# A change to a kernel

A Trainium2 kernel in raw Bass. Each change is traced through the code before it is run; then its result is given, and at the end why.

## The inputs

From the reference program:

~~~python
D_MODEL = 2048
BATCH = 1
SEQ = 256
DEPTH = 2
GRID_W = 64
CTX_LEN = 256
ROPE_THETA = 10000.0
Q_BLOCK = 128
LN_EPS = 1e-6
RMS_EPS = 1e-6
A_HEADS = 8
A_Q_LORA = 768
A_KV_LORA = 512
A_NOPE = 128
A_ROPE = 64
A_V = 128
A_SCALE = (A_NOPE + A_ROPE) ** -0.5
B_HEADS = 8
B_KV_HEADS = 2
B_GROUP = B_HEADS // B_KV_HEADS
B_HEAD_DIM = 128
B_SCALE = B_HEAD_DIM ** -0.5
A_WIDTH = A_HEADS * A_V
B_WIDTH = B_HEADS * B_HEAD_DIM
ATTN_WIDTH = A_WIDTH + B_WIDTH
ATTN_IN = A_Q_LORA + A_KV_LORA + A_ROPE + B_WIDTH + 2 * B_KV_HEADS * B_HEAD_DIM + ATTN_WIDTH
C_EXPAND = 2
C_WIDTH = C_EXPAND * D_MODEL
C_GROUPS = 16
C_GROUP_DIM = C_WIDTH // C_GROUPS
N_EVEN = (DEPTH + 1) // 2
N_ODD = DEPTH // 2
DEEPNORM_ALPHA = (2.0 * DEPTH) ** 0.25
DEEPNORM_BETA = (8.0 * DEPTH) ** -0.25
DEPTH_2 = 1
CHUNK = 64
D_MIX = D_MODEL
D_CONV = D_MIX // 2
D_SSM = D_MIX - D_CONV
CONV_WIDTH = 31
SSM_GROUP = 16
SSM_GROUPS = D_SSM // SSM_GROUP
SSM_STATE = 64
N_MEM = 256
MEM_HEADS = 4
EPS = 1e-6
def setup_inputs(seed=0):
    out = dict(first_inputs(seed))
    for name, value in second_inputs(seed + 1).items():
        if name != "x":
            out[name + "_2"] = value
    return out
def setup_inputs(seed=0):
    import zlib
    import numpy as np
    out = dict(_drawn_inputs(seed))
    spreads = {}
    factors = {'ctx': 7.685,
     'c_ctx': 4.068,
     'ada_b': 8.0,
     'ln_b': 3.04,
     'wq_b': 7.668,
     'q_lora_norm': 8.0,
     'kv_lora_norm': 8.0,
     'wkv_b': 3.464,
     'q_norm_b': 8.0,
     'k_norm_b': 8.0,
     'conv_ln_b_2': 4.048,
     'ssm_lam_re_2': 64.0,
     'norm_mem_g_2': 8.0,
     'mem_norm_g_2': 6.256,
     'norm_ffn_g_2': 8.0,
     'peer_w_q_2': 2.935,
     'peer_keys_2': 2.911,
     'peer_u_2': 3.246,
     'peer_v_2': 2.948}
    for name, (base, spread) in spreads.items():
        noise = np.random.default_rng([zlib.crc32(name.encode()), seed]).standard_normal(out[name].shape)
        drawn = base * np.exp(spread * noise) if base else spread * noise
        out[name] = __import__('jax').numpy.asarray(drawn.astype(out[name].dtype))
    for name, factor in factors.items():
        out[name] = (out[name] * factor).astype(out[name].dtype)
    return out
~~~

## The kernel

This version passes the check below. Parts that the changes do not touch are left out, as marked.

~~~python
from contextlib import ExitStack
import numpy as np
import concourse.bass as bass
from concourse import mybir
F32 = mybir.dt.float32
F32R = mybir.dt.float32r
U32 = mybir.dt.uint32
ACT = mybir.ActivationFunctionType
ALU = mybir.AluOpType
AX_X = mybir.AxisListType.X
P = 128
D = 2048
KD = D // P
SEQ = 256
# ... lines 15 to 17 left out
Q_LORA, KV_LORA, ROPE_A, HEADS, HD = 768, 512, 64, 8, 128
KV_HEADS = 2
A_SCALE = (HD + ROPE_A) ** -0.5
B_SCALE = HD ** -0.5
C_WIDTH, C_GROUPS, C_DIM = 4096, 16, 256
D_CONV, TAPS = 1024, 31
# ... lines 24 to 26 left out
PH_TILES = 2
# ... lines 28 to 38 left out
for _name, _w in [("cvec", 32), ("ada_b0", 48), ("ada_b1", 48), ("q_lora", 6), ("kv_lora", 4), ("mix_g", 16),
                  ("conv_b", 8), ("conv_ln_g", 8), ("conv_ln_b", 8), ("grp_conv", 8), ("grp_ssm", 8),
# ... lines 41 to 48 left out
    def wait(self, *marks):
        for m in marks:
            if m is None:
                continue
            if isinstance(m, list):
                self.wait(*m)
                continue
            sem, value = m
            if self.seen.get(sem.name, 0) < value:
                self.eng.wait_ge(sem, value)
                self.seen[sem.name] = value
    def done(self, ins):
        self.count += 1
        ins.then_inc(self.sem, 1)
        return (self.sem, self.count)
    def last(self):
        return (self.sem, self.count) if self.count else None
# ... lines 66 to 68 left out
    def done(self, ins):
        self.count += 16
        ins.then_inc(self.sem, 16)
        return (self.sem, self.count)
class Banks:
    def __init__(self, banks):
        self.banks, self.free, self.at = banks, [None] * len(banks), 0
    def take(self):
        i = self.at
        self.at = (i + 1) % len(self.banks)
        return i
class Core:
    def __init__(self, nc, ctx):
        self.nc, self.ctx = nc, ctx
        self.PE = Engine(nc.tensor, self.sem("pe_done"))
        self.V = Engine(nc.vector, self.sem("dve_done"))
        self.A = Engine(nc.scalar, self.sem("act_done"))
        self.G = Engine(nc.gpsimd, self.sem("pool_done"))
        self.S = Engine(nc.sync, self.sem("sp_done"))
# ... lines 88 to 93 left out
        self.arena = self.sb("arena", [P, ARENA])
# ... lines 95 to 102 left out
        self.aux = Banks([self.ps(f"aux{i}") for i in range(4)])
        self.flip = 0
        self.background = []
        self.steps = 1
        self.owed = 0.0
    def step(self, n=None):
        if n is None:
            self.owed += self.steps
            n = int(self.owed)
            self.owed -= n
            if not n:
                return
        left = n or -1
        while self.background and left:
            if next(self.background[0], None) is None:
                self.background.pop(0)
            else:
                left -= 1
# ... lines 121 to 126 left out
    def at(self, first, *shape):
        n = 1
        for s in shape:
            n *= s
        assert first + n <= ARENA, (first, shape)
        ap = self.arena[:, first:first + n]
        if len(shape) == 2:
            return ap.rearrange("p (a b) -> p a b", a=shape[0])
        if len(shape) == 3:
            return ap.rearrange("p (a b c) -> p a b c", a=shape[0], b=shape[1])
        return ap
# ... lines 138 to 149 left out
    def barrier(self, pool=False):
        engines = (self.PE, self.V, self.A) + ((self.G,) if pool else ())
# ... lines 152 to 175 left out
    def evac(self, dst, src, ready, scale=None, bias=None, same=False):
        if not same:
            self.flip ^= 1
        if self.flip:
            self.V.wait(ready)
            if scale is None:
                return self.V.done(self.nc.vector.tensor_copy(dst, src))
            if bias is None:
                return self.V.done(self.nc.vector.tensor_scalar(dst, src, scale, None, ALU.mult))
            return self.V.done(self.nc.vector.tensor_scalar(dst, src, scale, bias, ALU.mult, ALU.add))
        self.A.wait(ready)
        if scale is None:
            return self.A.done(self.nc.scalar.copy(dst, src))
        if bias is None:
            return self.A.done(self.nc.scalar.activation(dst, src, ACT.Identity, scale=scale))
        return self.A.done(self.nc.scalar.activation(dst, src, ACT.Identity, bias=bias, scale=scale))
    def linear_rows(self, W, n0, n1, lhs, tiles, lhs_ready, evac, kc=8):
        nc, PE = self.nc, self.PE
        K = W.shape[0] // P
        PE.wait(lhs_ready)
        for n in range(n0, n1, 512):
            w = min(512, n1 - n)
            ids = [self.lin.take() for _ in tiles]
            for i in ids:
                PE.wait(self.lin.free[i])
            for c in range(0, K, kc):
# ... lines 202 to 204 left out
                for i, t in zip(ids, tiles):
# ... lines 206 to 212 left out
                self.step()
    def linear_cols(self, W, n0, n1, rhs, R, rhs_ready, evac, kc=8):
        nc, PE = self.nc, self.PE
# ... lines 216 to 218 left out
        for n in range(n0, n1, 512):
# ... lines 220 to 224 left out
            for c in range(0, K, kc):
# ... lines 226 to 242 left out
                self.step()
    def turn(self, src, dst, nk, nt, ready, gain=None, shift=None):
        nc, PE = self.nc, self.PE
        PE.wait(ready)
        kk = max(1, 4 // nt)
        for k0 in range(0, nk, kk):
            i = self.aux.take()
            PE.wait(self.aux.free[i])
            ks = range(k0, min(nk, k0 + kk))
# ... lines 252 to 266 left out
    def parts(self, x, hi, lo, ready):
        nc, V, A = self.nc, self.V, self.A
        A.wait(ready)
        marks = []
        for o in range(0, x.shape[1], 1024):
# ... lines 272 to 274 left out
            marks.append(V.done(nc.vector.tensor_tensor(lo[:, s], x[:, s], hi[:, s].bitcast(F32), ALU.subtract)))
        return marks
    def turn_parts(self, src, x, hi, lo, ready, gain=None, shift=None):
        marks = []
        for k0 in range(0, KD, 4):
            m = self.turn(lambda k, t: src(k0 + k, t), lambda k: x[:, (k0 + k) * SEQ:(k0 + k + 1) * SEQ], 4, NT, ready[k0 // 4],
# ... lines 281 to 285 left out
    def weight_parts(self, W, n0, n1, kc):
        nc, V, A = self.nc, self.V, self.A
        for n in range(n0, n1, 512):
            w = min(512, n1 - n)
            for c in range(0, W.shape[0] // P, kc):
                wt, arrived, slot = self.load(
                    W[c * P:(c + kc) * P, n:n + w].rearrange("(k p) n -> p k n", p=P), kc, w)
                for g in range(0, kc, PARTS_K):
# ... lines 294 to 299 left out
                    m = V.done(nc.vector.tensor_tensor(lo, wt[:, g:g + PARTS_K, :], hi.bitcast(F32), ALU.subtract))
                    if g + PARTS_K == kc:
                        self.release(slot, m)
                        self.step()
                    yield n, w, c + g, hi, lo, m, q
    def ahead(self, items):
        made = []
        for item in items:
            made.append(item)
            if len(made) == PARTS_BUFS:
                yield made.pop(0)
        yield from made
    def split_rows(self, W, n0, n1, lhs, x_marks, evac, kc=8):
        nc, PE = self.nc, self.PE
# ... lines 314 to 331 left out
        nc, PE = self.nc, self.PE
# ... lines 333 to 355 left out
    def rstd(self, dst, src, ready, mul, tmp):
        nc, V, A = self.nc, self.V, self.A
        v, s = tmp
        V.wait(ready)
        m = V.done(nc.vector.tensor_scalar(v, src, mul, EPS, ALU.mult, ALU.add))
        A.wait(m)
        m = A.done(nc.scalar.activation(s, v, ACT.Sqrt))
        V.wait(m)
        V.wait(V.done(nc.vector.reciprocal(dst, s)))
        V.wait(V.done(nc.vector.tensor_tensor(s, dst, dst, ALU.mult)))
        V.wait(V.done(nc.vector.tensor_tensor(s, s, v, ALU.mult)))
        V.wait(V.done(nc.vector.tensor_scalar(s, s, -0.5, 1.5, ALU.mult, ALU.add)))
        m = V.done(nc.vector.tensor_tensor(dst, dst, s, ALU.mult))
        V.wait(m)
        return m
    def row_moments(self):
        nc, V = self.nc, self.V
# ... lines 373 to 375 left out
        self.rstd(self.st[:, 0:NT], self.mv[:, :, 1], m, 1.0, (self.st[:, 8:8 + NT], self.st[:, 16:16 + NT]))
    def layer_norm_rows(self, src, dst, ready):
        nc, V = self.nc, self.V
        V.wait(ready)
# ... lines 380 to 387 left out
        return self.apply_blocks(
            lambda t, s: nc.vector.tensor_scalar(dst(t)[:, s], src(t)[:, s], self.mv[:, t, 0:1], self.st[:, t:t + 1],
                                                 ALU.subtract, ALU.mult),
            lambda t, s: nc.scalar.activation(dst(t)[:, s], src(t)[:, s], ACT.Identity, bias=self.st[:, 40:41],
                                              scale=self.st[:, t:t + 1]))
# ... lines 393 to 398 left out
    def squares(self, t, n, x, ready):
        self.A.wait(ready, self.A.last())
        return self.A.done(self.nc.scalar.activation(self.junk[:, :], x, ACT.Square,
                                                     accum_out=self.sq[:, t, n // 512:n // 512 + 1]))
    def rms_rows(self, src, dst, ready, known=False, tiles=range(NT)):
        nc, V, A = self.nc, self.V, self.A
        if not known:
            for t in tiles:
                for n in range(0, D, 512):
                    self.squares(t, n, src(t)[:, n:n + 512], ready)
        V.wait(A.last())
        t0, t1 = tiles[0], tiles[-1] + 1
        m = V.done(nc.vector.tensor_reduce(self.st[:, 24 + t0:24 + t1], self.sq[:, t0:t1, :], AX_X, ALU.add))
        self.rstd(self.st[:, t0:t1], self.st[:, 24 + t0:24 + t1], m, 1.0 / D,
# ... lines 413 to 416 left out
        return self.apply_blocks(
            lambda t, s: nc.vector.tensor_scalar(dst(t)[:, s], src(t)[:, s], self.st[:, t:t + 1], None, ALU.mult),
            lambda t, s: nc.scalar.activation(dst(t)[:, s], src(t)[:, s], ACT.Identity, scale=self.st[:, t:t + 1]))
    def spread_column(self, col, dst, ready):
        nc, PE, V = self.nc, self.PE, self.V
        for b in range(4):
            i = self.aux.take()
            V.wait(ready, PE.last())
            for j in range(4):
                m = V.done(nc.vector.tensor_scalar(self.diag[:, j, :], self.ident[:, :],
                                                   col[:, b * 4 + j:b * 4 + j + 1], None, ALU.mult))
# ... lines 428 to 435 left out
    def col(self, name, j=None):
        a, w = COLS[name]
        return self.colpack[:, a:a + w] if j is None else self.colpack[:, a + j:a + j + 1]
def constants(c, I):
# ... lines 440 to 458 left out
    for e in (c.PE, c.V, c.A, c.G):
        e.wait(m)
def softmax_rows(c, psum, ready, scale, prob, n, tmp):
    nc, V, A = c.nc, c.V, c.A
    V.wait(ready)
    V.wait(V.done(nc.vector.tensor_reduce(tmp[:, 0:1], psum, AX_X, ALU.max)))
    m = V.done(nc.vector.tensor_scalar(tmp[:, 1:2], tmp[:, 0:1], -scale, None, ALU.mult))
    A.wait(m)
    m = A.done(nc.scalar.activation(prob, psum, ACT.Exp, bias=tmp[:, 1:2], scale=scale, accum_out=tmp[:, 2:3]))
    V.wait(m)
    V.wait(V.done(nc.vector.reciprocal(tmp[:, 3:4], tmp[:, 2:3])))
    return V.done(nc.vector.tensor_scalar(prob, prob, tmp[:, 3:4], None, ALU.mult)), m
def modulation(c, I, layer, blocks, who):
    nc, PE, V = c.nc, c.PE, c.V
    W = I["ada_w"][layer]
    reduced = None
    for n in blocks:
        for ch in range(2):
# ... lines 477 to 479 left out
            for k in range(8):
                if k == 4:
                    yield True
# ... lines 483 to 494 left out
            yield True
# ... lines 496 to 504 left out
        c.m_mod = V.done(nc.vector.tensor_tensor(
            c.mod[:, layer, j:j + 4, 0:who], c.aux.banks[i][:, 0:4 * who].rearrange("p (a b) -> p a b", b=who),
            c.col("ada_b%d" % layer)[:, j:j + 4].unsqueeze(2).broadcast_to([P, 4, who]), ALU.add))
# ... lines 508 to 511 left out
        c.aux.free[i] = [c.m_mod]
        yield True
def attention_input(c, I, name, w):
# ... lines 515 to 517 left out
    yield True
    c.A.wait(c.m_mod)
    for k0 in range(0, KD, 4):
# ... lines 521 to 523 left out
        yield True
    c.release(slot, c.PE.last())
def stage_start(c, I, dr):
    nc, PE, V, A = c.nc, c.PE, c.V, c.A
# ... lines 528 to 531 left out
    V.wait(A.done(nc.scalar.activation(c.cv[:, :, :], c.col("cvec").rearrange("p (a b) -> p a b", a=2), ACT.Silu)))
    V.wait(arrived)
    m = c.rms_rows(lambda t: mem[:, t, :], lambda t: mem[:, t, :], arrived)
    mT = c.turn(lambda k, t: mem[:, t, k * P:(k + 1) * P], lambda k: memT[:, k, :], KD, NT, m,
                gain=lambda k: c.col("memn_g", k))
    c.release(slot, PE.last())
    inputs = [attention_input(c, I, name, w) for w, name in enumerate(("x", "ctx"))]
    c.background = [modulation(c, I, 0, range(0, 2 * D, 512), 2)] + inputs
    c.steps = 3.2
# ... lines 541 to 548 left out
    c.step(0)
    c.background = [modulation(c, I, 0, range(2 * D, 3 * D, 512), 1), modulation(c, I, 1, range(0, 3 * D, 512), 1)]
    A.wait(V.last(), A.last())
    c.mem_kv_stored = s.done(nc.scalar.dma_start(dr["memv"], VV))
    c.steps = 2
def stage_phases(c, I, dr):
    nc, V, A, G = c.nc, c.V, c.A, c.G
# ... lines 556 to 559 left out
    lr, li = c.col("lam_re"), c.col("lam_im")
# ... lines 561 to 566 left out
    A.wait(A.done(nc.scalar.activation(dt, c.col("log_dt"), ACT.Exp)))
# ... lines 568 to 586 left out
    m = A.done(nc.scalar.activation(t1, th, ACT.Sin, scale=0.5))
# ... lines 588 to 599 left out
    v(vt(ki, ki, t2, ALU.subtract))
# ... lines 601 to 608 left out
    tmp = c.sb("phase_products", [P, 2, PH_TILES, SEQ // 2])
    c.G.wait(V.last(), A.last())
    pt = nc.gpsimd.tensor_tensor
    stored = None
    def g(ins):
        m = G.done(ins)
        G.wait(m)
        return m
    for b in range(S_TILES // PH_TILES):
        lo, hi = b * PH_TILES, (b + 1) * PH_TILES
        G.wait(stored)
        G.done(nc.gpsimd.memset(E[:, 0, :, 0:1], 1.0))
        G.done(nc.gpsimd.memset(E[:, 1, :, 0:1], 0.0))
        G.done(nc.gpsimd.tensor_copy(E[:, 0, :, 1], cs[:, lo:hi]))
        g(nc.gpsimd.tensor_copy(E[:, 1, :, 1], sn[:, lo:hi]))
        n = 2
        cn, sq, tt, uu = t0[:, 0:PH_TILES], t0[:, 8:8 + PH_TILES], t1[:, 0:PH_TILES], t1[:, 8:8 + PH_TILES]
        while n < SEQ:
            a, d = E[:, 0, :, n - 1], E[:, 1, :, n - 1]
            G.done(pt(tt, a, cs[:, lo:hi], ALU.mult))
            g(pt(uu, d, sn[:, lo:hi], ALU.mult))
            g(pt(cn, tt, uu, ALU.subtract))
            G.done(pt(tt, a, sn[:, lo:hi], ALU.mult))
            g(pt(uu, d, cs[:, lo:hi], ALU.mult))
            g(pt(sq, tt, uu, ALU.add))
            C = cn.unsqueeze(2).broadcast_to([P, PH_TILES, n])
            S = sq.unsqueeze(2).broadcast_to([P, PH_TILES, n])
            e0, e1 = E[:, 0, :, 0:n], E[:, 1, :, 0:n]
            x0, x1 = tmp[:, 0, :, 0:n], tmp[:, 1, :, 0:n]
            G.done(pt(x0, e0, C, ALU.mult))
            g(pt(x1, e1, S, ALU.mult))
            g(pt(E[:, 0, :, n:2 * n], x0, x1, ALU.subtract))
            G.done(pt(x0, e0, S, ALU.mult))
# ... lines 642 to 647 left out
def rope_rows(c, x, cos, sin, heads, half, tmp):
    nc, V = c.nc, c.V
    xe = x.rearrange("p h (f two) -> p h f two", two=2)
    x1, x2 = xe[:, :, :, 0], xe[:, :, :, 1]
    C = cos.unsqueeze(1).broadcast_to([P, heads, half])
    S = sin.unsqueeze(1).broadcast_to([P, heads, half])
    n = heads * half
    t = [tmp[:, i * n:(i + 1) * n].rearrange("p (h f) -> p h f", h=heads) for i in range(4)]
# ... lines 656 to 659 left out
    V.done(nc.vector.tensor_tensor(x1, t[0], t[1], ALU.subtract))
    m = V.done(nc.vector.tensor_tensor(x2, t[2], t[3], ALU.add))
    V.wait(m)
    return m
def post_norm(c, H, g_slot):
    nc, V = c.nc, c.V
    c.row_moments()
    gb, arrived, slot = g_slot
    V.wait(arrived)
    for t in range(NT):
        V.done(nc.vector.scalar_tensor_tensor(out=H[:, t, :], in0=H[:, t, :], scalar=c.mv[:, t, 0:1], in1=gb[:, 0:D],
                                              op0=ALU.subtract, op1=ALU.mult))
    V.wait(V.last())
    for t in range(NT):
        V.done(nc.vector.scalar_tensor_tensor(out=H[:, t, :], in0=H[:, t, :], scalar=c.st[:, t:t + 1],
                                              in1=gb[:, D:2 * D], op0=ALU.mult, op1=ALU.add))
    V.wait(V.last())
    c.release(slot, V.last())
    return V.last()
def load_gb(c, I, layer):
    i = c.take_slot()
    s = c.ring_sems[i]
    s.done(c.nc.sync.dma_start(c.ring[:, i, 0:D], I["ln_g"][layer].partition_broadcast(P)))
    m = s.done(c.nc.sync.dma_start(c.ring[:, i, D:2 * D], I["ln_b"][layer].partition_broadcast(P)))
    return c.ring[:, i, :], m, i
def stage_attention(c, I):
    nc, PE, V, A = c.nc, c.PE, c.V, c.A
    K1 = 1024
    hT = c.at(0, KD, 2 * SEQ)
    gT = c.at(8 * K1, KD, SEQ)
    cq = c.at(12 * K1, NT, Q_LORA)
    qb = c.at(12 * K1 + 1536, NT, 1024)
    kb = c.at(12 * K1 + 3584, 4, 256)
    ckv = c.at(12 * K1 + 4608, 4, KV_LORA)
    vb = c.at(12 * K1 + 6656, 4, 256)
    kpe = c.at(12 * K1 + 7680, 4, ROPE_A)
    base = 20 * K1
    cqT = c.at(base, 6, SEQ)
    qa = c.at(base + 1536, NT, HEADS * 192)
    ckvT = c.at(base + 4608, 4, 2 * SEQ)
    qbT = c.at(base + 6656, HEADS, SEQ)
    kbT = c.at(base + 8704, KV_HEADS, 2 * SEQ)
    kpeT = c.at(base + 9728, 2 * SEQ)
    qn = c.sb("qk_norm", [P, 2, HD])
    ss = c.sb("head_ss", [P, 3, 24])
    s = DmaSem(c.sem("qk_norm_loaded"))
    s.done(nc.scalar.dma_start(qn[:, 0, :], I["q_norm_b"][0].partition_broadcast(P)))
    m_qn = s.done(nc.scalar.dma_start(qn[:, 1, :], I["k_norm_b"][0].partition_broadcast(P)))
    ready = [V.last(), A.last()]
    V.wait(c.mem_kv_stored)
    A.wait(c.mem_kv_stored)
# ... lines 711 to 716 stand in the diff
    o_pe = o_kv + KV_LORA
    o_qb = o_pe + ROPE_A
    o_kb = o_qb + 1024
    o_g = o_kb + 512
    z(o_kv, o_pe, range(4), lambda t, n, w: ckv[:, t, n:n + w])
    z(o_pe, o_qb, range(4), lambda t, n, w: kpe[:, t, n:n + w])
    z(0, Q_LORA, range(2), lambda t, n, w: cq[:, t, n:n + w])
# ... lines 724 to 729 stand in the diff
    A.wait(m_z)
    V.wait(m_z, m_qn)
    for t in range(NT):
        A.wait(A.done(nc.scalar.activation(junk[:, 0:Q_LORA], cq[:, t, :], ACT.Square, accum_out=c.st[:, 24 + t:25 + t])))
    for t in range(4):
        A.wait(A.done(nc.scalar.activation(junk[:, 0:KV_LORA], ckv[:, t, :], ACT.Square, accum_out=c.st[:, 28 + t:29 + t])))
    m = A.last()
    c.rstd(c.st[:, 0:2], c.st[:, 24:26], m, 1.0 / Q_LORA, (c.st[:, 8:10], c.st[:, 16:18]))
    c.rstd(c.st[:, 2:6], c.st[:, 28:32], m, 1.0 / KV_LORA, (c.st[:, 10:14], c.st[:, 18:22]))
    for t in range(NT):
        V.done(nc.vector.tensor_scalar(cq[:, t, :], cq[:, t, :], c.st[:, t:t + 1], None, ALU.mult))
    for t in range(4):
        V.done(nc.vector.tensor_scalar(ckv[:, t, :], ckv[:, t, :], c.st[:, 2 + t:3 + t], None, ALU.mult))
    m_low = V.last()
    sq = qa[:, 1, 0:1024].rearrange("p (h d) -> p h d", h=8)
    V.wait(m_low)
    for t in range(NT):
        x = qb[:, t, :].rearrange("p (h d) -> p h d", h=8)
        V.wait(V.done(nc.vector.tensor_tensor(sq, x, x, ALU.mult)))
        V.wait(V.done(nc.vector.tensor_reduce(ss[:, 0, t * 8:t * 8 + 8], sq, AX_X, ALU.add)))
    for t in range(4):
        x = kb[:, t, :].rearrange("p (h d) -> p h d", h=2)
        V.wait(V.done(nc.vector.tensor_tensor(sq[:, 0:2, :], x, x, ALU.mult)))
        m = V.done(nc.vector.tensor_reduce(ss[:, 0, 16 + t * 2:18 + t * 2], sq[:, 0:2, :], AX_X, ALU.add))
        V.wait(m)
    c.rstd(ss[:, 1, :], ss[:, 0, :], m, 1.0 / HD, (ss[:, 2, :], ss[:, 0, :]))
    tmp = qa.rearrange("p a b -> p (a b)")
    for t in range(4):
        parts = [(kb, KV_HEADS, 1, 16 + t * 2)] + ([(qb, HEADS, 0, t * 8)] if t < NT else [])
        for x, heads, g, at in parts:
            r = ss[:, 1, at:at + heads]
            xv = x[:, t, :].rearrange("p (h d) -> p h d", h=heads)
            V.wait(V.done(nc.vector.tensor_tensor(xv, xv, r.unsqueeze(2).broadcast_to([P, heads, HD]), ALU.mult)))
            V.wait(V.done(nc.vector.tensor_tensor(xv, xv, qn[:, g, :].unsqueeze(1).broadcast_to([P, heads, HD]), ALU.mult)))
            if t < NT:
                rope_rows(c, xv, c.rope[:, t, 64:128], c.rope[:, t, 128:192], heads, 64, tmp)
    for t in range(NT):
        rope_rows(c, kpe[:, t:t + 1, :], c.rope[:, t, 0:32], c.rope[:, t, 32:64], 1, 32, tmp)
    m_rope = V.last()
    def evac_gate(j, cnt, ps, ready):
        A.wait(ready)
        return [A.done(nc.scalar.activation(gT[:, j:j + cnt, :], ps.rearrange("p (a b) -> p a b", b=SEQ), ACT.Silu))]
# ... lines 772 to 778 stand in the diff
           gain=lambda k: c.col("kv_lora", k))
    c.turn(lambda k, t: qb[:, t, k * P:(k + 1) * P], lambda k: qbT[:, k, :], 8, NT, m_rope)
    c.turn(lambda k, t: kb[:, t, k * P:(k + 1) * P], lambda k: kbT[:, k, :], 2, 4, m_rope)
    m_T = c.turn(lambda k, t: kpe[:, t, :], lambda k: kpeT[0:64, :], 1, 4, m_rope)
    gate(1536, D)
    c.barrier()
    kaT = c.at(0, HEADS, 2 * SEQ)
    va = c.at(4 * K1, 4, HEADS * HD)
    qT = c.at(12 * K1, HEADS, SEQ)
    qpeT = c.at(14 * K1, HEADS, SEQ)
    c.linear_rows(I["wq_b"][0], 0, HEADS * 192, lambda k, t: cqT[:, k, t * P:(t + 1) * P], range(NT), m_T,
                  lambda t, n, w, ps, r: [c.evac(qa[:, t, n:n + w], ps, r)], kc=6)
    m_qa = [V.last(), A.last()]
    Wkv = I["wkv_b"][0]
    for half in range(2):
        wt, arrived, slot = c.load(Wkv[:, half * 1024:(half + 1) * 1024].rearrange("(k p) n -> p k n", p=P), 4, 1024)
        wh = wt.rearrange("p k (h d) -> p k h d", h=4)
        PE.wait(arrived)
        for h in range(4):
            i = c.lin.take()
            PE.wait(c.lin.free[i])
            for k in range(4):
                mm = nc.tensor.matmul(c.lin.banks[i][:, :], wh[:, k, h, 0:HD], ckvT[:, k, :], start=(k == 0), stop=(k == 3))
            m = PE.done(mm)
            c.lin.free[i] = [c.evac(kaT[:, half * 4 + h, :], c.lin.banks[i][:, :], m)]
        for t in range(4):
            i = c.lin.take()
            PE.wait(c.lin.free[i])
            for k in range(4):
                mm = nc.tensor.matmul(c.lin.banks[i][:, :].rearrange("p (h d) -> p h d", h=4),
                                      ckvT[:, k, t * P:(t + 1) * P], wh[:, k, :, HD:2 * HD], start=(k == 0), stop=(k == 3))
            m = PE.done(mm)
            c.lin.free[i] = [c.evac(va[:, t, half * 512:(half + 1) * 512], c.lin.banks[i][:, :], m)]
        c.release(slot, m)
    V.wait(m_qa)
    tmp = c.diag[:, :, :].rearrange("p a b -> p (a b)")
    tmp2 = c.at(16 * K1 + 512, 1024)
    for t in range(NT):
        qv = qa[:, t, :].rearrange("p (h d) -> p h d", h=HEADS)[:, :, HD:]
        m = rope_rows(c, qv, c.rope[:, t, 0:32], c.rope[:, t, 32:64], HEADS, 32, tmp2)
    c.turn(lambda k, t: qa[:, t, k * 192:k * 192 + HD], lambda k: qT[:, k, :], 8, NT, m)
    m_q = c.turn(lambda k, t: qa[:, t, k * 192 + HD:(k + 1) * 192], lambda k: qpeT[0:64, k, :], 8, NT, m)
    m_q += [V.last(), A.last()]
    c.barrier()
    prob = c.at(base, 3, NT, 512)
    probT = c.at(base + 3072, 2, 4, SEQ)
    sm = c.sb("softmax_tmp", [P, 3, NT, 4])
    probT_read = [None] * 2
    prob_read = [None] * 3
    exps = {}
    def scores(h):
        A.wait(prob_read[h % 3])
        scale = A_SCALE if h < HEADS else B_SCALE
        banks = []
# ... lines 833 to 844 left out
        for t, (i, m) in enumerate(banks):
            tmp = sm[:, h % 3, t, :]
            V.wait(m)
            marks.append(V.done(nc.vector.tensor_reduce(tmp[:, 0:1], c.lin.banks[i][:, :], AX_X, ALU.max)))
        for t, (i, _) in enumerate(banks):
            tmp = sm[:, h % 3, t, :]
            V.wait(marks[t])
            A.wait(V.done(nc.vector.tensor_scalar(tmp[:, 1:2], tmp[:, 0:1], -scale, None, ALU.mult)))
            exps[h, t] = A.done(nc.scalar.activation(prob[:, h % 3, t, :], c.lin.banks[i][:, :], ACT.Exp,
                                                     bias=tmp[:, 1:2], scale=scale, accum_out=tmp[:, 2:3]))
            c.lin.free[i] = [exps[h, t]]
    def normalise(h):
        marks = []
        for t in range(NT):
            tmp = sm[:, h % 3, t, :]
            V.wait(exps[h, t])
            marks.append(V.done(nc.vector.reciprocal(tmp[:, 3:4], tmp[:, 2:3])))
# ... lines 862 to 890 left out
        c.aux.free[i] = [V.done(nc.vector.tensor_tensor(gT[:, h, :], gT[:, h, :], c.aux.banks[i][:, 0:SEQ], ALU.mult))]
# ... lines 892 to 894 left out
    for h in range(2 * HEADS):
# ... lines 896 to 900 left out
        c.step(1)
        mix(h, m_t)
        c.step(1)
# ... lines 904 to 906 left out
    nc, V = c.nc, c.V
# ... lines 908 to 918 left out
        V.wait(V.done(nc.vector.scalar_tensor_tensor(out=H[:, t, n:n + w], in0=x[:, t, n:n + w], scalar=ALPHA,
                                                     in1=u, op0=ALU.mult, op1=ALU.add)))
# ... lines 921 to 925 left out
def stage_attention_out(c, I, gT):
# ... lines 927 to 930 left out
    K1 = 1024
    x = c.at(16 * K1, NT, D)
    s = DmaSem(c.sem("x_loaded_again"))
    c.G.wait(c.V.last(), c.A.last(), c.PE.last())
# ... lines 935 to 941 left out
def stage_fourier(c, I, H):
    nc, PE, V, A = c.nc, c.PE, c.V, c.A
    K1 = 1024
# ... lines 945 to 960 left out
                 lambda t, n, w, ps, r: [c.evac(u[:, t, n:n + w], ps, r)])
    m_u = [V.last(), A.last()]
    def evac_gate(j, cnt, ps, ready):
        A.wait(ready)
        return [A.done(nc.scalar.activation(yT[:, j:j + cnt, :], ps.rearrange("p (a b) -> p a b", b=SEQ), ACT.Silu))]
    A.wait(V.last())
    c.split_cols(W, C_WIDTH, 2 * C_WIDTH, lambda a, k: hr[a][:, k * SEQ:(k + 1) * SEQ], m_h, evac_gate)
    V.wait(A.last())
    c.barrier()
    AB = c.at(4 * K1, 2, 2, 512)
    ab_read = [None, None]
    PE.wait(m_dft, m_u)
    for g in range(C_GROUPS):
        par = g % 2
        marks = []
        for ch in range(2):
            i = c.lin.take()
            PE.wait(c.lin.free[i])
            o = g * C_DIM + ch * P
            for t in range(NT):
                mm = nc.tensor.matmul(c.lin.banks[i][:, :], u[:, t, o:o + P], dft[:, t, :], start=(t == 0), stop=(t == NT - 1))
            m = PE.done(mm)
            V.wait(ab_read[par])
            A.wait(ab_read[par])
            e = c.evac(AB[:, par, ch, :], c.lin.banks[i][:, :], m)
            c.lin.free[i] = [e]
            marks.append(e)
        PE.wait(marks)
        i = c.aux.take()
        PE.wait(c.aux.free[i])
        for co in range(2):
            q = slice(co * P, (co + 1) * P)
            for ch in range(2):
                nc.tensor.matmul(c.aux.banks[i][:, co * SEQ:(co + 1) * SEQ], dft[:, ch, q], AB[:, par, ch, 0:SEQ],
                                 start=(ch == 0), stop=False)
            for ch in range(2):
                mm = nc.tensor.matmul(c.aux.banks[i][:, co * SEQ:(co + 1) * SEQ], ndft[:, ch, q],
                                      AB[:, par, ch, SEQ:2 * SEQ], start=False, stop=(ch == 1))
        m = PE.done(mm)
        ab_read[par] = m
        V.wait(m)
        y = yT[:, 2 * g:2 * g + 2, :]
        c.aux.free[i] = [V.done(nc.vector.tensor_tensor(y, y, c.aux.banks[i][:, :].rearrange("p (a b) -> p a b", b=SEQ), ALU.mult))]
    m_y = V.last()
    c.barrier()
    gate_row = c.at(4 * K1, D)
    m_gate = c.spread_column(c.mod[:, 1, 32:48, 0], gate_row, None)
    y_lo = c.at_r(20 * K1, C_WIDTH // P * SEQ)
    m = gated_residual(c, I["w_out_fourier"][0], c.at(20 * K1, C_WIDTH // P * SEQ), c.at_r(12 * K1, C_WIDTH // P * SEQ),
# ... lines 1010 to 1026 stand in the diff
    NC = D_CONV // P
    PAD = TAPS - 1
    uT = c.at(4 * K1, NC, SEQ)
    cpad = c.at(6 * K1, NC, SEQ + PAD)
    convT = c.at(9 * K1, NC, SEQ)
    ysT = c.at(11 * K1, NC, SEQ)
    hn = c.at(13 * K1, NT, D)
    aT = c.at(21 * K1, NC, SEQ)
    gT = c.at(23 * K1, NC, SEQ)
    m = c.rms_rows(lambda t: H[:, t, :], lambda t: hn[:, t, :], V.last())
    hr = [c.at_r(9 * K1, KD * SEQ), c.at_r(25 * K1, KD * SEQ)]
    m_h = c.turn_parts(lambda k, t: hn[:, t, k * P:(k + 1) * P], c.at(17 * K1, KD * SEQ), hr[0], hr[1], m,
                       gain=lambda k: c.col("mix_g", k))
    m_zero = V.done(nc.vector.memset(cpad[:, :, 0:PAD], 0.0))
    W = I["w_in_2"][0]
    def to(dst):
        return lambda j, cnt, ps, r: [c.evac(dst[:, j:j + cnt, :], ps.rearrange("p (a b) -> p a b", b=SEQ), r)]
    def to_sigmoid(j, cnt, ps, r):
        A.wait(r)
        return [A.done(nc.scalar.activation(gT[:, j:j + cnt, :], ps.rearrange("p (a b) -> p a b", b=SEQ), ACT.Sigmoid))]
    rhs = lambda a, k: hr[a][:, k * SEQ:(k + 1) * SEQ]
    c.split_cols(W, 2 * D_CONV, 3 * D_CONV, rhs, m_h, to(uT))
    m_u = [V.last(), A.last()]
    c.split_cols(W, 0, D_CONV, rhs, m_h, to(aT))
    c.split_cols(W, D_CONV, 2 * D_CONV, rhs, m_h, to_sigmoid)
    V.wait(V.last(), A.last())
    m_c = V.done(nc.vector.tensor_tensor(cpad[:, :, PAD:], aT, gT, ALU.mult))
    c.barrier(pool=True)
    o = 13 * K1
    bufs = [[c.at(o + K1 * (6 * par + i), S_BATCH, SEQ) for i in range(6)] for par in range(2)]
    pre = c.at(o + 12 * K1, 4, 512)
    tabs, arrived, slot_t = c.load(I["s5_b"].rearrange("(k p) n -> p k n", p=P), 8, 256)
    m_tab = arrived
    C = c.at(o + 4 * K1, 2, S_TILES, 32)
    CK = c.at(27 * K1, 2, S_TILES, 32)
    s = DmaSem(c.sem("s5_c_loaded"))
    m_c_in = s.done(nc.scalar.dma_start(C.rearrange("p a b h -> p (a b h)"), I["s5_c"]))
    V.wait(m_c_in)
    kr = c.kap[:, 0, :].unsqueeze(2).broadcast_to([P, S_TILES, 32])
    ki = c.kap[:, 1, :].unsqueeze(2).broadcast_to([P, S_TILES, 32])
    x = c.at(o, 2, S_TILES, 32)
    V.done(nc.vector.tensor_tensor(CK[:, 0], C[:, 0], kr, ALU.mult))
    V.done(nc.vector.tensor_tensor(x[:, 0], C[:, 1], ki, ALU.mult))
    V.done(nc.vector.tensor_tensor(CK[:, 1], C[:, 0], ki, ALU.mult))
    V.wait(V.done(nc.vector.tensor_tensor(x[:, 1], C[:, 1], kr, ALU.mult)))
    V.done(nc.vector.tensor_tensor(CK[:, 0], CK[:, 0], x[:, 0], ALU.subtract))
    V.wait(V.done(nc.vector.tensor_tensor(CK[:, 1], CK[:, 1], x[:, 1], ALU.add)))
    m_ck = V.done(nc.vector.tensor_scalar(CK[:, 1], CK[:, 1], -1.0, None, ALU.mult))
    V.wait(m_ck)
    dg = c.diag
    dg_read = [None] * 4
    PE.wait(m_c, m_zero)
    def conv_tile(k):
        i = c.aux.take()
        PE.wait(c.aux.free[i])
        for tap in range(TAPS):
            q = tap % 4
            A.wait(dg_read[q])
            m = A.done(nc.scalar.activation(dg[:, q, :], c.ident[:, :], ACT.Copy,
                                            scale=c.col("conv_w", k * TAPS + tap)))
            PE.wait(m)
            mm = nc.tensor.matmul(c.aux.banks[i][:, 0:SEQ], dg[:, q, :], cpad[:, k, tap:tap + SEQ],
                                  start=(tap == 0), stop=(tap == TAPS - 1))
            dg_read[q] = PE.done(mm)
        A.wait(dg_read[q])
        c.aux.free[i] = [A.done(nc.scalar.activation(convT[:, k, :], c.aux.banks[i][:, 0:SEQ], ACT.Identity,
                                                     bias=c.col("conv_b", k)))]
    inputs = {}
    def state_inputs(k):
        PE.wait(m_tab, m_u)
        for jj in range(S_BATCH):
            r = slice(32 * jj, 32 * jj + 32)
            i = c.lin.take()
            PE.wait(c.lin.free[i])
            for part in range(2):
                mm = nc.tensor.matmul(c.lin.banks[i][:, part * SEQ:(part + 1) * SEQ],
# ... lines 1103 to 1108 stand in the diff
        a, b, t1, t2, t3, t4 = bufs[k % 2]
        E, m_e, slot_e = c.load(dr["phase"][k], 2 * S_BATCH, SEQ, after=c.phases_stored)
        V.wait(m_e, states_read[k % 2])
        G.wait(m_e, states_read[k % 2])
        for jj in range(S_BATCH):
            i, m = inputs[k, jj]
            V.wait(m)
            bank = c.lin.banks[i][:, :].rearrange("p (a b) -> p a b", a=2)
            q = 2 * (jj % 2)
            tc = pre[:, q, :].rearrange("p (a b) -> p a b", a=2)
            ts = pre[:, q + 1, :].rearrange("p (a b) -> p a b", a=2)
            V.done(nc.vector.tensor_tensor(tc, bank, E[:, jj, :].unsqueeze(1).broadcast_to([P, 2, SEQ]), ALU.mult))
            m = V.done(nc.vector.tensor_tensor(ts, bank, E[:, S_BATCH + jj, :].unsqueeze(1).broadcast_to([P, 2, SEQ]), ALU.mult))
            c.lin.free[i] = [m]
            V.wait(m)
            V.done(nc.vector.tensor_tensor(a[:, jj, :], tc[:, 0, :], ts[:, 1, :], ALU.add))
            m = V.done(nc.vector.tensor_tensor(b[:, jj, :], tc[:, 1, :], ts[:, 0, :], ALU.subtract))
        V.wait(m)
        for jj in range(S_BATCH):
            j = k * S_BATCH + jj
            rho = c.rho[:, j:j + 1].broadcast_to([P, SEQ])
            V.done(nc.vector.tensor_tensor_scan(t1[:, jj, :], rho, a[:, jj, :], 0.0, ALU.mult, ALU.add))
            m = V.done(nc.vector.tensor_tensor_scan(t2[:, jj, :], rho, b[:, jj, :], 0.0, ALU.mult, ALU.add))
        cosv, sinv = E[:, 0:S_BATCH, :], E[:, S_BATCH:, :]
        V.wait(m)
        G.wait(m)
        G.done(nc.gpsimd.tensor_tensor(t3, t1, sinv, ALU.mult))
        G.wait(G.done(nc.gpsimd.tensor_tensor(t4, t2, cosv, ALU.mult)))
        m_im = G.done(nc.gpsimd.tensor_tensor(t3, t3, t4, ALU.add))
        V.done(nc.vector.tensor_tensor(a, t1, cosv, ALU.mult))
# ... lines 1139 to 1145 stand in the diff
        PE.wait(c.aux.free[i], m_ck, m_re, m_im)
        for jj in range(S_BATCH):
            j = k * S_BATCH + jj
            out = c.aux.banks[i][32 * jj:32 * jj + 32, 0:SEQ]
            nc.tensor.matmul(out, CK[:, 0, j, :], a[:, jj, :], start=True, stop=False)
            mm = nc.tensor.matmul(out, CK[:, 1, j, :], t3[:, jj, :], start=False, stop=True)
        m = PE.done(mm)
        states_read[k % 2] = m
        V.wait(m)
# ... lines 1155 to 1168 stand in the diff
        return [A.done(nc.scalar.activation(sg[:, j:j + cnt, :], ps.rearrange("p (a b) -> p a b", b=SEQ), ACT.Sigmoid))]
    zr = [c.at_r(25 * K1, NC * SEQ), c.at_r(27 * K1, NC * SEQ)]
# ... lines 1171 to 1201 stand in the diff
    nc, V = c.nc, c.V
    m_y = c.parts(yT, hi, lo, ready)
    pair = (hi, lo)
    def evac(t, n, w, ps, r):
        V.wait(r)
        m = V.done(nc.vector.tensor_tensor(H[:, t, n:n + w], H[:, t, n:n + w], ps, ALU.add))
        c.squares(t, n, H[:, t, n:n + w], m)
        return [m]
    c.split_rows(W, 0, D, lambda a, k, t: pair[a][:, k * SEQ + t * P:k * SEQ + (t + 1) * P], m_y, evac)
    V.wait(V.last())
    c.barrier(pool=True)
def stage_memory(c, I, dr, H):
    nc, PE, V, A = c.nc, c.PE, c.V, c.A
    K1 = 1024
    hn = c.at(4 * K1, NT, D)
    qT = c.at(12 * K1, KD, SEQ)
    oT = c.at(16 * K1, KD, SEQ)
    prob = c.at(20 * K1, MEM_HEADS, NT, SEQ)
    probT = c.at(22 * K1, MEM_HEADS, NT, SEQ)
    sm = c.sb("mem_softmax_tmp", [P, MEM_HEADS * NT, 4])
    m = c.rms_rows(lambda t: H[:, t, :], lambda t: hn[:, t, :], None, known=True)
    hr = [c.at_r(16 * K1, KD * SEQ), c.at_r(24 * K1, KD * SEQ)]
    m_h = c.turn_parts(lambda k, t: hn[:, t, k * P:(k + 1) * P], c.at(8 * K1, KD * SEQ), hr[0], hr[1], m,
                       gain=lambda k: c.col("mem_g", k))
    VV, KT = c.at(4 * K1, NT, D), c.at(8 * K1, KD, SEQ)
    s = DmaSem(c.sem("mem_values_back"))
    G = c.G
    G.wait(c.mem_kv_stored, PE.last())
    m_v = s.done(nc.gpsimd.dma_start(VV, dr["memv"]))
    s = DmaSem(c.sem("mem_keys_back"))
    G.wait(m_h)
    m_k = s.done(nc.gpsimd.dma_start(KT, dr["memk"]))
    c.split_cols(I["w_q_mem_2"][0], 0, D, lambda a, k: hr[a][:, k * SEQ:(k + 1) * SEQ], m_h,
                 lambda j, cnt, ps, r: [c.evac(qT[:, j:j + cnt, :], ps.rearrange("p (a b) -> p a b", b=SEQ), r)])
    m_q = [V.last(), A.last()]
    PE.wait(m_q, m_k)
    KH = MEM_HD // P
    banks = []
    for h in range(MEM_HEADS):
        i = c.lin.take()
        PE.wait(c.lin.free[i])
        for t in range(NT):
            for k in range(KH):
                mm = nc.tensor.matmul(c.lin.banks[i][:, t * SEQ:(t + 1) * SEQ], qT[:, h * KH + k, t * P:(t + 1) * P],
                                      KT[:, h * KH + k, :], start=(k == 0), stop=(k == KH - 1))
        banks.append((i, PE.done(mm)))
    for h, (i, m) in enumerate(banks):
        marks = []
        for t in range(NT):
# ... lines 1251 to 1253 left out
        c.lin.free[i] = marks
# ... lines 1255 to 1262 left out
        c.aux.free[i] = [e]
# ... lines 1264 to 1278 left out
def top16(c, lists, vals, idx, n):
    nc, V = c.nc, c.V
# ... lines 1281 to 1287 left out
    for one in passes:
        V.wait(V.last())
        for q in range(n):
            V.done(one(q))
            if q % 4 == 3:
                yield True
    V.wait(V.last())
def stage_experts(c, I, H, out):
    nc, PE, V, A, G = c.nc, c.PE, c.V, c.A, c.G
    K1 = 1024
# ... lines 1298 to 1339 left out
    def choose(t, group):
# ... lines 1341 to 1359 left out
        yield True
        i1q = i1.rearrange("p (q k) -> p q k", k=TOPK)
        v1q = small[:, 0, :].rearrange("p (q k) -> p q k", k=TOPK)
        yield from top16(c, lambda q: sc[:, 2 * h0 + q, :], lambda q: v1q[:, 2 * h0 + q, :],
                         lambda q: i1q[:, 2 * h0 + q, :], 2 * HH)
        V.done(nc.vector.tensor_copy(small[:, 2, ls], i1[:, ls]))
        V.wait(V.done(nc.vector.tensor_tensor(
            cand[:, hs], v1[:, hs, 0, :].unsqueeze(3).broadcast_to([P, HH, TOPK, TOPK]),
            v1[:, hs, 1, :].unsqueeze(2).broadcast_to([P, HH, TOPK, TOPK]), ALU.add)))
        tv = top.rearrange("p (h k) -> p h k", h=8)
        pv = pos.rearrange("p (h k) -> p h k", h=8)
        yield from top16(c, lambda q: cand[:, h0 + q, :, :].rearrange("p a b -> p (a b)"),
# ... lines 1372 to 1376 left out
        iot = c.iota[:, :].unsqueeze(1).broadcast_to([P, TOPK, TOPK])
        for f, sd, e in ((pif, 0, e1), (pjf, 1, e2)):
            for h in range(h0, h0 + HH):
                V.done(nc.vector.tensor_tensor(eq[:, h], f[:, h, :].unsqueeze(2).broadcast_to([P, TOPK, TOPK]), iot, ALU.is_equal))
            V.wait(V.last())
            V.wait(V.done(nc.vector.tensor_tensor(
                eq[:, hs], eq[:, hs], i1f[:, hs, sd, :].unsqueeze(2).broadcast_to([P, HH, TOPK, TOPK]), ALU.mult)))
            V.wait(V.done(nc.vector.tensor_reduce(e[:, hs, :], eq[:, hs], AX_X, ALU.add)))
            yield True
        V.wait(V.done(nc.vector.scalar_tensor_tensor(out=idxf[:, ks], in0=small[:, 9, ks], scalar=float(E_KEYS),
                                                     in1=small[:, 10, ks], op0=ALU.mult, op1=ALU.add)))
        m_idx[t, group] = V.done(nc.vector.tensor_copy(idx[:, t, ks], idxf[:, ks]))
        yield True
        gt = g[:, t, ks].rearrange("p (h k) -> p h k", h=HH)
        th = tv[:, hs, :]
        m = V.done(nc.vector.tensor_tensor(gt, th, th[:, :, 0:1].broadcast_to([P, HH, TOPK]), ALU.subtract))
# ... lines 1393 to 1397 left out
        m_gate[t, group] = V.done(nc.vector.tensor_tensor(gt, gt, hsum[:, hs].unsqueeze(2).broadcast_to([P, HH, TOPK]),
                                                         ALU.mult))
        V.wait(m_gate[t, group])
    for group in range(GROUPS):
# ... lines 1402 to 1406 left out
        if group == 0:
            c.background = [choose(0, 0)]
            c.steps = 1.5
    c.step(0)
# ... lines 1411 to 1429 left out
    for t in range(NT):
        for table in (U, VT):
            for k in range(E_SLOTS):
# ... lines 1433 to 1436 left out
                G.wait(m_idx[t, k // (HH * TOPK)])
                G.wait(read[q])
# ... lines 1439 to 1441 left out
                if table is U:
                    m = V.done(nc.vector.tensor_tensor_reduce(
                        out=bufs[q], in0=bufs[q], in1=hn[:, t, :], scale=1.0, scalar=0.0, op0=ALU.mult, op1=ALU.add,
# ... lines 1445 to 1460 left out
        c.rms_rows(lambda t: H[:, t, :], None, V.last(), tiles=range(t, t + 1))
# ... lines 1462 to 1467 left out
def program(nc, I, out):
    with ExitStack() as ctx:
# ... lines 1470 to 1480 left out
        c.step(0)
# ... lines 1482 to 1488 left out
def kernel(**inputs):
# ... lines 1490 to 1504 left out
    packed = {
# ... lines 1506 to 1509 left out
        "conv_ln_g": _columns(X["conv_ln_g_2"]), "conv_ln_b": _columns(X["conv_ln_b_2"]),
        "grp_conv": _columns(X["grp_norm_conv_g_2"]), "grp_ssm": _columns(X["grp_norm_ssm_g_2"]),
# ... lines 1512 to 1541 left out
    in_map, I = {}, {}
# ... lines 1543 to 1545 left out
        I[name] = nc.dram_tensor(f"in_{name}", a.shape, _mybir.dt.from_np(a.dtype), kind="ExternalInput").ap()
# ... lines 1547 to 1550 left out
~~~

## The check

Each version is built for the chip and then run in the instruction-level simulator with its race detector on. The run must end, and the outputs must be finite and agree with the reference within bounds. A version can fail by a data race, a semaphore race, a deadlock, NaN or inf, wrong values, a read of memory that it has not written, or a refusal by the build. The simulator fills memory that was never written with NaN and refuses most reads of bytes that still belong to an earlier tile.

## Change 1, to the kernel above

~~~diff
--- before.py
+++ after.py
@@ -711,6 +711,7 @@
     W = I["w_in_attn"][0]
     lhs = lambda k, t: hT[:, k, t * P:(t + 1) * P]
     def z(n0, n1, tiles, dst):
+        c.steps = len(tiles)
         c.linear_rows(W, n0, n1, lhs, tiles, ready,
                       lambda t, n, w, ps, r: [c.evac(dst(t, n - n0, w), ps, r)])
     o_kv = Q_LORA
@@ -724,6 +725,7 @@
     z(o_qb, o_kb, range(2), lambda t, n, w: qb[:, t, n:n + w])
     def kv_b(t, n, w, ps, r):
         return [c.evac(kb[:, t, :], ps[:, 0:256], r), c.evac(vb[:, t, :], ps[:, 256:512], r, same=True)]
+    c.steps = 4
     c.linear_rows(W, o_kb, o_g, lhs, range(4), ready, kv_b)
     m_z = [V.last(), A.last()]
     junk = qa[:, 0, 0:1024]
@@ -772,7 +774,9 @@
     def gate(n0, n1):
         c.linear_cols(W, o_g + n0, o_g + n1, lambda k: hT[:, k, 0:SEQ], SEQ, ready,
                       lambda j, cnt, ps, r: evac_gate(n0 // P + j, cnt, ps, r))
+    c.steps = 0
     gate(0, 1536)
+    c.steps = 2
     c.turn(lambda k, t: cq[:, t, k * P:(k + 1) * P], lambda k: cqT[:, k, :], 6, NT, m_rope,
            gain=lambda k: c.col("q_lora", k))
     c.turn(lambda k, t: ckv[:, t, k * P:(k + 1) * P], lambda k: ckvT[:, k, :], 4, 4, m_rope,
@@ -1010,17 +1014,47 @@
                        y_lo, m_y, gate_row, H, H, m_gate)
     post_norm(c, H, load_gb(c, I, 1))
     c.barrier()
-def column_sums(c, x, nk, square, ready, tmp):
-    nc, PE, G = c.nc, c.PE, c.G
+def column_sums(c, x, nk, ready):
+    nc, PE = c.nc, c.PE
     i = c.aux.take()
-    if square:
-        G.wait(ready)
-        ready = G.done(nc.gpsimd.tensor_tensor(tmp, x, x, ALU.mult))
-        x = tmp
     PE.wait(ready, c.aux.free[i])
     for k in range(nk):
         mm = nc.tensor.matmul(c.aux.banks[i][:, 0:SEQ], c.ones[:, :], x[:, k, :], start=(k == 0), stop=(k == nk - 1))
     return i, PE.done(mm)
+def feature_rstd(c, squares, nk, ready, stat):
+    i, m = column_sums(c, squares, nk, ready)
+    c.rstd(stat[:, 0, :], c.aux.banks[i][:, 0:SEQ], m, 1.0 / (nk * P), (stat[:, 1, :], stat[:, 2, :]))
+    c.aux.free[i] = [c.V.last()]
+def scale_features(c, x, nk, name, stat):
+    for k in range(nk):
+        c.V.done(c.nc.vector.scalar_tensor_tensor(out=x[:, k, :], in0=x[:, k, :], scalar=c.col(name, k),
+                                                  in1=stat[:, 0, :], op0=ALU.mult, op1=ALU.mult))
+def conv_norms(c, convT, NC, cen, squares, stat):
+    nc, V, A = c.nc, c.V, c.A
+    def spread(row):
+        return row.unsqueeze(1).broadcast_to([P, NC, SEQ])
+    i, m = column_sums(c, convT, NC, A.last())
+    V.wait(m)
+    V.wait(V.done(nc.vector.tensor_scalar(stat[:, 3, :], c.aux.banks[i][:, 0:SEQ], 1.0 / D_CONV, None, ALU.mult)))
+    c.aux.free[i] = [V.last()]
+    m = V.done(nc.vector.tensor_tensor(cen, convT, spread(stat[:, 3, :]), ALU.subtract))
+    yield True
+    A.wait(m)
+    m = A.done(nc.scalar.activation(squares, cen, ACT.Square))
+    yield True
+    feature_rstd(c, squares, NC, m, stat)
+    m = V.done(nc.vector.tensor_tensor(cen, cen, spread(stat[:, 0, :]), ALU.mult))
+    yield True
+    A.wait(m)
+    for k in range(NC):
+        m = A.done(nc.scalar.activation(convT[:, k, :], cen[:, k, :], ACT.Silu, bias=c.col("conv_ln_b", k),
+                                        scale=c.col("conv_ln_g", k)))
+    A.wait(m)
+    m = A.done(nc.scalar.activation(squares, convT, ACT.Square))
+    yield True
+    feature_rstd(c, squares, NC, m, stat)
+    scale_features(c, convT, NC, "grp_conv", stat)
+    yield True
 def stage_mixer(c, I, dr, H):
     nc, PE, V, A, G = c.nc, c.PE, c.V, c.A, c.G
     K1 = 1024
@@ -1103,6 +1137,8 @@
                                       tabs[r, k, part * P:(part + 1) * P], uT[r, k, :], start=True, stop=True,
                                       skip_group_check=True)
             inputs[k, jj] = (i, PE.done(mm))
+    cpad_space = c.at(6 * K1, NC, SEQ)
+    stat = c.at(29 * K1, 4, SEQ)
     states_read = [None, None]
     state_inputs(0)
     for k in range(NC):
@@ -1139,7 +1175,12 @@
         V.wait(V.done(nc.vector.tensor_tensor(b, t2, sinv, ALU.mult)))
         m_re = V.done(nc.vector.tensor_tensor(a, a, b, ALU.subtract))
         c.release(slot_e, m_re, m_im)
-        conv_tile(k)
+        if k < NC // 2:
+            conv_tile(2 * k)
+            conv_tile(2 * k + 1)
+        elif k == NC // 2:
+            c.background = [conv_norms(c, convT, NC, c.at(25 * K1, NC, SEQ), cpad_space, stat)]
+        c.step(1)
         if k + 1 < NC:
             state_inputs(k + 1)
         i = c.aux.take()
@@ -1155,14 +1196,12 @@
         m = V.done(nc.vector.scalar_tensor_tensor(out=ysT[:, k, :], in0=uT[:, k, :], scalar=c.col("ssm_d", k),
                                                   in1=c.aux.banks[i][:, 0:SEQ], op0=ALU.mult, op1=ALU.add))
         c.aux.free[i] = [m]
+        c.step(1)
+    c.step(0)
     c.release(slot_t, PE.last())
     c.barrier(pool=True)
     zT = c.at(o, NC, SEQ)
     sg = c.at(o + 2 * K1, NC, SEQ)
-    tmp = c.at(o + 4 * K1, NC, SEQ)
-    cen = c.at(o + 6 * K1, NC, SEQ)
-    stat = c.at(o + 8 * K1, 6, SEQ)
-    tmp2 = c.at(o + 10 * K1, NC, SEQ)
     m_z = A.done(nc.scalar.activation(zT, ysT, ACT.Gelu_apprx_tanh))
     def glu(j, cnt, ps, r):
         A.wait(r)
@@ -1171,31 +1210,12 @@
     c.split_cols(I["ssm_glu_w_2"][0], 0, D_CONV, lambda a, k: zr[a][:, k * SEQ:(k + 1) * SEQ],
                  c.parts(c.at(o, NC * SEQ), zr[0], zr[1], m_z), glu)
     m_sg = A.last()
-    def spread(row):
-        return row.unsqueeze(1).broadcast_to([P, NC, SEQ])
-    i, m = column_sums(c, convT, NC, False, A.last(), None)
-    V.wait(m)
-    V.wait(V.done(nc.vector.tensor_scalar(stat[:, 0, :], c.aux.banks[i][:, 0:SEQ], 1.0 / D_CONV, None, ALU.mult)))
-    c.aux.free[i] = [V.last()]
-    m = V.done(nc.vector.tensor_tensor(cen, convT, spread(stat[:, 0, :]), ALU.subtract))
-    i, m = column_sums(c, cen, NC, True, m, tmp)
-    c.rstd(stat[:, 1, :], c.aux.banks[i][:, 0:SEQ], m, 1.0 / D_CONV, (stat[:, 2, :], stat[:, 3, :]))
-    c.aux.free[i] = [V.last()]
-    V.wait(V.done(nc.vector.tensor_tensor(cen, cen, spread(stat[:, 1, :]), ALU.mult)))
-    A.wait(V.last())
-    for k in range(NC):
-        m = A.done(nc.scalar.activation(convT[:, k, :], cen[:, k, :], ACT.Silu, bias=c.col("conv_ln_b", k),
-                                        scale=c.col("conv_ln_g", k)))
     V.wait(m_sg)
-    m_ys = V.done(nc.vector.tensor_tensor(ysT, zT, sg, ALU.mult))
-    for x, m_x, name, tt in ((convT, m, "grp_conv", tmp), (ysT, m_ys, "grp_ssm", tmp2)):
-        i, m1 = column_sums(c, x, NC, True, m_x, tt)
-        c.rstd(stat[:, 1, :], c.aux.banks[i][:, 0:SEQ], m1, 1.0 / D_CONV, (stat[:, 2, :], stat[:, 3, :]))
-        c.aux.free[i] = [V.last()]
-        for k in range(NC):
-            V.done(nc.vector.scalar_tensor_tensor(out=x[:, k, :], in0=x[:, k, :], scalar=c.col(name, k),
-                                                  in1=stat[:, 1, :], op0=ALU.mult, op1=ALU.mult))
-        V.wait(V.last())
+    m = V.done(nc.vector.tensor_tensor(ysT, zT, sg, ALU.mult))
+    A.wait(m)
+    m = A.done(nc.scalar.activation(zT, ysT, ACT.Square))
+    feature_rstd(c, zT, NC, m, stat)
+    scale_features(c, ysT, NC, "grp_ssm", stat)
     add_product(c, I["w_out_2"][0], c.at(9 * K1, KD * SEQ), c.at_r(25 * K1, KD * SEQ), c.at_r(9 * K1, KD * SEQ),
                 [V.last(), PE.last()], H)
 def add_product(c, W, yT, hi, lo, ready, H):
~~~

### Trace

1. The hunks, in the diff's order.
 - `z` sets `c.steps = len(tiles)`. It touches only the pace of background work.
 - `c.steps = 4` before the `kv_b` rows: pace.
 - `c.steps = 0` around `gate(0, 1536)`, then `c.steps = 2`: pace.
 - `column_sums` loses its GpSimd squaring. `feature_rstd`, `scale_features` and the generator `conv_norms` are new; they use `convT`, `cen`, `squares`, `stat` and the aux banks.
 - `cpad_space = c.at(6 * K1, NC, SEQ)` and `stat = c.at(29 * K1, 4, SEQ)` are new arena views.
 - `conv_tile` runs twice per k for k below 4. At k = 4 `conv_norms` becomes background with `cen` at `c.at(25 * K1, NC, SEQ)`. One `c.step(1)` follows.
 - A second `c.step(1)` ends each k, and `c.step(0)` follows the loop.
 - After the GLU the old conv normalisation is gone. The SSM norm squares into `zT` on ScalarE.

2. Pace. Can `c.steps = 0` loop for ever, since `left = n or -1` treats zero as "all"? With `n is None`, `self.owed += 0` leaves a fraction below 1, `n = int(self.owed)` gives 0, and `if not n: return` leaves. With steps 4, n is 4 and four yields of modulation are taken. The loop ends when `self.background` is empty. The ring and aux use inside `modulation` lies partly in left-out lines, so nothing firmer can be said of those interleavings.

3. Arena extents, in fp32 elements per partition, K1 = 1024. NC = 1024/128 = 8, and `o = 13 * K1`.
 - The output slice `32 * jj:32 * jj + 32` and 4 row groups of 128 partitions give S_BATCH = 4. With j = k * 4 + jj up to 31, S_TILES = 32.
 - `bufs`: 12 buffers of 4 * 256 = 1024, so 13K to 25K.
 - `pre = c.at(o + 12 * K1, 4, 512)`: starts at 25K, 2048 long, so 25K to 27K.
 - `CK`: 2 * 32 * 32 = 2048 at 27K, so to 29K.
 - `stat`: 4 * 256 = 1024 at 29K, so to 30K = 30720. `kpeT = c.at(base + 9728, 2 * SEQ)` ends at 20480 + 9728 + 512 = 30720, which the assert already accepts. `stat` fits.
 - `cpad`: 8 * 286 = 2288 at 6K. `cpad_space` is 2048 at 6K and lies within it.
 - `cen`: 8 * 256 = 2048 at 25K, so 25K to 27K.
 The interval of `cen` equals that of `pre`. Is `pre` dead when `cen` is live?

4. Use of `pre`. Each k, for each jj, VectorE does `V.done(nc.vector.tensor_tensor(tc, bank, ...))` and the same for `ts`, where `tc = pre[:, q, :]` and q = 0, 2, 0, 2. This is under no condition on k, so it runs at k = 0, 4, 5, 6 and 7. The four rows of 512 are all overwritten each trip.

5. First trips. At k = 0, `conv_tile(0)` and `conv_tile(1)` run, and at k = 3 tiles 6 and 7. All 8 tiles of `convT` (9K to 11K) are written before k = 4. Does the second tile reuse a diagonal slot too early? `A.wait(dg_read[q])` precedes each write of `dg[:, q, :]`, and `PE.wait(m)` precedes each read. Each tile takes its own bank under `PE.wait(c.aux.free[i])`. The doubled convolution closes. If any older background remained, `step(1)` would advance it; for k = 0 to 3 no new generator is installed.

6. k = 4, first `c.step(1)`. `column_sums(c, convT, NC, A.last())` makes PE wait for every convolution evacuation, then V waits the matmul mark. V writes `stat[:, 3, :]`, waits for it, and writes `cen`. Do earlier reads of `pre` by V finish first? In k = 4 the last a/b operations are followed by `V.wait(m)` before the scans, so those reads are complete. The first `cen` write is ordered.

7. k = 4, second `c.step(1)`, after the `ysT` update. The generator resumes: `A.wait(m)`, then `m = A.done(nc.scalar.activation(squares, cen, ACT.Square))`, then yields. ScalarE is now reading 25K to 27K. Could the `squares` write meet a pending `cpad` read? A waited V's `cen` mark, V waited the column-sum matmuls, and those come after the convolution matmuls, which complete in program order by the Trainium skill's TensorE page. That side closes.

8. k = 5, start. V issues `V.wait(m_e, states_read[k % 2])`: `m_e` is the phase DMA and `states_read[1]` the PE mark of k = 3. Next is `V.wait(m)` with m from `inputs[5, 0]`, a PE mark of `state_inputs(5)`. Then it writes `tc`, rows at 25K. Does any of these marks imply that the Square has finished?
 - `state_inputs(5)` was issued in k = 4 after the first step and before the second, so before the Square existed. Its waits are `m_tab`, `m_u` and `c.lin.free[i]`, the last being V marks.
 - The DMA slot was released by `c.release(slot_e, m_re, m_im)`, marks of V and G.
 - The PE wait on the Square mark stands in `feature_rstd(c, squares, NC, m, stat)`, reached only at the first `c.step(1)` of k = 5, after all four jj trips have written `pre`.
 - The `ysT` update waits only for PE, and the Square was issued after it.
 Nothing orders the ScalarE read of `cen` with the VectorE write of `pre`. The Trainium skill's overview says engines run in parallel unless a semaphore stands between them, and calls unsynchronised access to the same memory a hazard. This is a write-after-read race on SBUF on every build.

9. What follows even if the Square wins. At k = 5's first step V does `tensor_tensor(cen, cen, spread(stat[:, 0, :]), ALU.mult)`. By then `cen` holds the products of bank and phase from k = 5, not centred convolution. The Silu on ScalarE at the second step of k = 5 would therefore give wrong `convT`. That Silu also reads `cen` with no wait in V before k = 6 writes `pre`: a second race of the same kind. Both follow the first.

10. Remaining steps of the generator. k = 5 takes yields three and four, and k = 6 takes the fifth. The second `feature_rstd` makes PE wait for the Square of `convT`, and V waits PE inside `rstd` before `scale_features` rewrites `convT`. `rstd` ends in `V.wait(m)`, so the reading of `stat[:, 0, :]` is ordered, and the aux bank is freed by V's last mark after its read. No cycle of waits appears: every mark waited for belongs to an instruction already issued.

11. After the loop. Does the new Square into `zT` race with V's read? `m` is the product `ysT` from `zT` and `sg`, and `A.wait(m)` precedes the write. `feature_rstd` leads PE to wait that Square, V waits PE, and `scale_features` then scales `ysT`. `add_product` gets `[V.last(), PE.last()]`, which covers the scaling. `stat` at 29K lies above `zr` (25K to 29K), so the GLU parts do not touch it. Each new VectorE operation reads at most one PSUM tensor. This part closes.

12. Weighing. The pace changes show no fault in printed lines, `stat` and `cpad_space` close, and the doubled convolution closes. `cen` shares all 2048 elements with `pre`, which is still rewritten at k = 5, 6 and 7. The first event met is VectorE's unordered write at k = 5 against ScalarE's Square; wrong values would come only after it. The race detector should stop the run there.

Verdict before the run: it fails with a data race (chance of passing: 2 in 100).

### Result

The version failed with a data race.

~~~text
RaceCondition: Single-core race (core 0)
WRITE(arena) without proper synchronization with prior op READ(arena) which is Activation instruction #1078, but this WRITE is only synchronized with Activation instructions through #1077.
Prior Instruction I-16481 : ACT Activation wait:S[dve_done]>=1870 out=[dt.float32@arena_set+6144:[[30720, 128], [1, 2048]]] in=[dt.float32@arena_set+25600:[[30720, 128], [1, 2048]], 0, 1, 0] func=ActivationFunctionType.Square  update:S[act_done]++1
Current Instruction I-16488 : DVE TensorTensor wait:S[ring_slot2]>=816 out=[dt.float32@arena_set+25600:[[30720, 128], [1, 512]]] in=[dt.float32@lin2_set:[[512, 128], [1, 512]], dt.float32@ring_set+8192:[[16384, 128], [0, 2], [1, 256]]] op=AluOpType.mult  update:S[dve_done]++1
~~~

## Trying a fix

Step 8 found this: I-16481 is ScalarE's Square reading `cen` at arena element 25600, I-16488 VectorE's k = 5 write of `tc` in `pre` there, ordered only through Activation #1077. `cen` needs live-free space through k = 7; `convT` offers it, also covering step 9's Silu.

~~~diff
--- before.py
+++ after.py
@@ -1180,5 +1180,5 @@
             conv_tile(2 * k + 1)
         elif k == NC // 2:
-            c.background = [conv_norms(c, convT, NC, c.at(25 * K1, NC, SEQ), cpad_space, stat)]
+            c.background = [conv_norms(c, convT, NC, convT, cpad_space, stat)]
         c.step(1)
         if k + 1 < NC:
~~~

With `cen` on `convT`, nothing of the generator touches 25K to 27K. The mean subtraction waits for the column-sum matmuls, the rstd product waits through PE for the Square, and the Silu waits for that product. Every in-place operation reads and writes equal elements. No space is added. What remains is a fault hidden so far in the later generator steps, the new tail, or left-out helper lines; the printed waits make that unlikely. Chance of passing: 88 in 100.

The patched version passed the check.

The run confirms that the kernel passes with `cen` aliased to `convT`; the patched version was not run on a chip. This cures the fault: no generator access falls in `pre` any more, and no wait was added. The background overlap and the pace changes stay. Only the separate copy of the centred values is given up. A wait before `tc` alone would not serve, since `cen` is read again after `pre` is rewritten. The try's "through k = 7" is too long: the last read of `cen` is the Silu issued in k = 5, and VectorE waits past it, through PE, in the first step of k = 6.

## Why change 1 failed

The deciding rule comes from the message and from the Trainium skill's overview: a read by one engine must be ordered by a semaphore before another engine overwrites the bytes. Before the change `cen` lay at 19K and was used only after the loop's `c.barrier(pool=True)`, when `pre` was finished. A chip would be harmed, since the engines run in parallel and a late Square would see new data (not run).

The trace in hindsight. The verdict was right. Steps 3, 4 and 8 decide the case and hold: equal intervals, `pre` rewritten on every k, and no wait that includes the Square. The second race of step 9, the Silu's read of `cen` against the k = 6 write of `pre`, follows from the same overlap; the patched version lacks it, because that Silu reads `convT`. Step 9's claim of overwritten values was not run. Step 2 rested partly on left-out lines of `modulation`; the patched version keeps those pace changes, so under this check they do no harm.

To carry over. When post-loop work is moved into a loop as a background generator, compare the element range of each scratch view with every buffer the loop still rewrites. Where two overlap, look for the order between each generator access and the loop's next access to those bytes; a value that is still needed after the loop's write needs other space.
